# Last expert-gate build packed into half as many tiles, with row fills, low-part splits and tail loads rescheduled around it

A Trainium2 kernel in raw Bass, reviewed for correctness before it was run.

## The reference

~~~python
import math
import jax, jax.numpy as jnp
from jax import lax
import numpy as np
D_MODEL = 1024
BATCH = 1
SEQ = 512
DEPTH = 1
CHUNK = 64
EPS = 1e-6
NEG = -1e30
SWA_HEADS = 8
SWA_KV_HEADS = 2
SWA_HEAD_DIM = 64
SWA_WINDOW = 128
SWA_WINDOW_CHUNKS = SWA_WINDOW // CHUNK
MLA_HEADS = 8
MLA_Q_RANK = 256
MLA_KV_RANK = 128
MLA_NOPE_DIM = 64
MLA_ROPE_DIM = 32
MLA_V_DIM = 64
MLA_Q_BLOCK = 128
ROPE_THETA = 10000.0
SWA_Q_COLS = SWA_HEADS * SWA_HEAD_DIM
SWA_KV_COLS = SWA_KV_HEADS * SWA_HEAD_DIM
IN_COLS = SWA_Q_COLS + 2 * SWA_KV_COLS + MLA_Q_RANK + MLA_KV_RANK + MLA_ROPE_DIM
D_MIX = SWA_HEADS * SWA_HEAD_DIM + MLA_HEADS * MLA_V_DIM
PEER_HEADS = 8
PEER_N_KEYS = 128
PEER_N_EXPERTS = PEER_N_KEYS * PEER_N_KEYS
PEER_KEY_DIM = 128
PEER_TOPK = 16
PEER_TOKEN_BLOCK = 128
kernel_name = "hybrid_swa_mla_peer_adaln_block"
def rms_norm(x, g):
    xf = x.astype(jnp.float32)
    y = xf * lax.rsqrt(jnp.mean(xf * xf, axis=-1, keepdims=True) + EPS)
    return (y * g.astype(jnp.float32)).astype(x.dtype)
def rope(x, positions):
    d = x.shape[-1]
    freqs = ROPE_THETA ** (-jnp.arange(0, d, 2, dtype=jnp.float32) / d)
    ang = positions.astype(jnp.float32)[..., None] * freqs
    cos = jnp.cos(ang)[:, :, None, :]
    sin = jnp.sin(ang)[:, :, None, :]
    xf = x.astype(jnp.float32)
    x1, x2 = xf[..., : d // 2], xf[..., d // 2:]
    return jnp.concatenate([x1 * cos - x2 * sin, x1 * sin + x2 * cos], axis=-1).astype(x.dtype)
def alibi_slopes(n_heads):
    return jnp.exp2(-8.0 * jnp.arange(1, n_heads + 1, dtype=jnp.float32) / n_heads)
def swa_mixer(q, k, v, positions, q_norm, k_norm, sinks):
    B, S = q.shape[0], q.shape[1]
    NC = S // CHUNK
    G = SWA_HEADS // SWA_KV_HEADS
    W = SWA_WINDOW_CHUNKS
    q = rms_norm(q, q_norm).astype(jnp.float32) * (SWA_HEAD_DIM ** -0.5)
    k = rms_norm(k, k_norm).astype(jnp.float32)
    qc = q.reshape(B, NC, CHUNK, SWA_KV_HEADS, G, SWA_HEAD_DIM)
    def band(t):
        tc = t.reshape((B, NC, CHUNK) + t.shape[2:])
        pad = [(0, 0), (W - 1, 0)] + [(0, 0)] * (tc.ndim - 2)
        tp = jnp.pad(tc, pad)
        return jnp.concatenate([tp[:, j:j + NC] for j in range(W)], axis=2)
    kb = band(k)
    vb = band(v.astype(jnp.float32))
    pb = band(positions)
    scores = jnp.einsum('bcqkgd,bcskd->bckgqs', qc, kb)
    pq = positions.reshape(B, NC, CHUNK)
    dist = jnp.abs(pq[..., :, None] - pb[..., None, :]).astype(jnp.float32)
    slopes = alibi_slopes(SWA_HEADS).reshape(SWA_KV_HEADS, G)
    scores = scores - slopes[None, None, :, :, None, None] * dist[:, :, None, None]
    key_chunk = jnp.arange(NC)[:, None] - (W - 1) + jnp.arange(W * CHUNK)[None, :] // CHUNK
    valid = key_chunk >= 0
    scores = jnp.where(valid[None, :, None, None, None, :], scores, NEG)
    sink = sinks.astype(jnp.float32).reshape(SWA_KV_HEADS, G)[None, None, :, :, None, None]
    m = jnp.maximum(jnp.max(scores, axis=-1, keepdims=True), sink)
    p = jnp.exp(scores - m)
    denom = jnp.sum(p, axis=-1, keepdims=True) + jnp.exp(sink - m)
    o = jnp.einsum('bckgqs,bcskd->bcqkgd', p / denom, vb)
    return o.reshape(B, S, SWA_HEADS * SWA_HEAD_DIM)
def mla_mixer(c_q, c_kv, k_rope, positions, q_a_norm, kv_a_norm, w_uq, w_ukv, q_norm, k_norm):
    B, S = c_q.shape[0], c_q.shape[1]
    H = MLA_HEADS
    q = (rms_norm(c_q, q_a_norm) @ w_uq).reshape(B, S, H, MLA_NOPE_DIM + MLA_ROPE_DIM)
    q = jnp.concatenate([q[..., :MLA_NOPE_DIM], rope(q[..., MLA_NOPE_DIM:], positions)], axis=-1)
    kv = (rms_norm(c_kv, kv_a_norm) @ w_ukv).reshape(B, S, H, MLA_NOPE_DIM + MLA_V_DIM)
    k_nope, v = kv[..., :MLA_NOPE_DIM], kv[..., MLA_NOPE_DIM:]
    kr = rope(k_rope[:, :, None, :], positions)
    k = jnp.concatenate([k_nope, jnp.broadcast_to(kr, (B, S, H, MLA_ROPE_DIM))], axis=-1)
    q = rms_norm(q, q_norm).astype(jnp.float32) * ((MLA_NOPE_DIM + MLA_ROPE_DIM) ** -0.5)
    k = rms_norm(k, k_norm).astype(jnp.float32)
    v = v.astype(jnp.float32)
    outs = []
    for i in range(S // MLA_Q_BLOCK):
        start, end = i * MLA_Q_BLOCK, (i + 1) * MLA_Q_BLOCK
        s = jnp.einsum('bqhd,bkhd->bhqk', q[:, start:end], k[:, :end])
        q_chunk = (start + jnp.arange(MLA_Q_BLOCK)) // CHUNK
        k_chunk = jnp.arange(end) // CHUNK
        s = jnp.where(k_chunk[None, :] <= q_chunk[:, None], s, NEG)
        p = jax.nn.softmax(s, axis=-1)
        outs.append(jnp.einsum('bhqk,bkhd->bqhd', p, v[:, :end]))
    return jnp.concatenate(outs, axis=1).reshape(B, S, H * MLA_V_DIM)
def peer_ffn(h, w_query, sub_keys, u_table, v_table):
    B, S, D = h.shape
    T = B * S
    K = PEER_TOPK
    xt = h.reshape(T, D)
    q = (xt @ w_query).reshape(T, PEER_HEADS, 2, PEER_KEY_DIM // 2).astype(jnp.float32)
    s = jnp.einsum('thpd,hpnd->thpn', q, sub_keys.astype(jnp.float32))
    s_top, i_top = lax.top_k(s, K)
    cand = (s_top[:, :, 0, :, None] + s_top[:, :, 1, None, :]).reshape(T, PEER_HEADS, K * K)
    best, bi = lax.top_k(cand, K)
    ia, ib = bi // K, bi % K
    e = (jnp.take_along_axis(i_top[:, :, 0], ia, axis=-1) * PEER_N_KEYS
         + jnp.take_along_axis(i_top[:, :, 1], ib, axis=-1))
    g = jax.nn.softmax(best, axis=-1).astype(h.dtype)
    def block_fn(args):
        xb, eb, gb = args
        a = jax.nn.gelu(jnp.einsum('tkd,td->tk', u_table[eb], xb), approximate=False)
        return jnp.einsum('tk,tkd->td', gb * a, v_table[eb])
    nb = T // PEER_TOKEN_BLOCK
    y = lax.map(block_fn, (xt.reshape(nb, PEER_TOKEN_BLOCK, D),
                           e.reshape(nb, PEER_TOKEN_BLOCK, PEER_HEADS * K),
                           g.reshape(nb, PEER_TOKEN_BLOCK, PEER_HEADS * K)))
    return y.reshape(B, S, D)
def hybrid_layer(x, c, positions, w_ada, b_ada, norm1_g, norm2_g, w_in,
                 swa_q_norm, swa_k_norm, swa_sinks, mla_q_a_norm, mla_kv_a_norm,
                 mla_w_uq, mla_w_ukv, mla_q_norm, mla_k_norm, w_out,
                 peer_w_query, peer_sub_keys, peer_u, peer_v):
    B, S, D = x.shape
    ada = c @ w_ada + b_ada
    shift1, scale1, gate1, shift2, scale2, gate2 = [t[:, None, :] for t in jnp.split(ada, 6, axis=-1)]
    h = rms_norm(x, norm1_g) * (1.0 + scale1) + shift1
    z = h @ w_in
    o0 = SWA_Q_COLS
    o1 = o0 + SWA_KV_COLS
    o2 = o1 + SWA_KV_COLS
    o3 = o2 + MLA_Q_RANK
    o4 = o3 + MLA_KV_RANK
    q_a = z[..., :o0].reshape(B, S, SWA_HEADS, SWA_HEAD_DIM)
    k_a = z[..., o0:o1].reshape(B, S, SWA_KV_HEADS, SWA_HEAD_DIM)
    v_a = z[..., o1:o2].reshape(B, S, SWA_KV_HEADS, SWA_HEAD_DIM)
    out_a = swa_mixer(q_a, k_a, v_a, positions, swa_q_norm, swa_k_norm, swa_sinks)
    out_b = mla_mixer(z[..., o2:o3], z[..., o3:o4], z[..., o4:], positions,
                      mla_q_a_norm, mla_kv_a_norm, mla_w_uq, mla_w_ukv, mla_q_norm, mla_k_norm)
    mix = jnp.concatenate([out_a, out_b], axis=-1).astype(x.dtype) @ w_out
    x = x + gate1 * mix
    h2 = rms_norm(x, norm2_g) * (1.0 + scale2) + shift2
    x = x + gate2 * peer_ffn(h2, peer_w_query, peer_sub_keys, peer_u, peer_v)
    return x
def setup_inputs(seed: int = 0) -> dict:
    key = jax.random.key(seed)
    ks = jax.random.split(key, 24)
    f32 = jnp.float32
    L = DEPTH
    def nrm(k, shape, scale):
        return jax.random.normal(k, shape, f32) * scale
    def gain(k, shape):
        return 1.0 + 0.05 * jax.random.normal(k, shape, f32)
    x = jax.random.normal(ks[0], (BATCH, SEQ, D_MODEL), f32)
    c = jax.random.normal(ks[1], (BATCH, D_MODEL), f32)
    positions = (jnp.arange(SEQ, dtype=jnp.int32)[None, :]
                 + jax.random.randint(ks[2], (BATCH, 1), 0, 1024, dtype=jnp.int32))
    return {
        'x': x,
        'c': c,
        'positions': positions,
        'w_ada': nrm(ks[3], (L, D_MODEL, 6 * D_MODEL), 0.5 * D_MODEL ** -0.5),
        'b_ada': nrm(ks[4], (L, 6 * D_MODEL), 0.02),
        'norm1_g': gain(ks[5], (L, D_MODEL)),
        'norm2_g': gain(ks[6], (L, D_MODEL)),
        'w_in': nrm(ks[7], (L, D_MODEL, IN_COLS), D_MODEL ** -0.5),
        'swa_q_norm': gain(ks[8], (L, SWA_HEAD_DIM)),
        'swa_k_norm': gain(ks[9], (L, SWA_HEAD_DIM)),
        'swa_sinks': nrm(ks[10], (L, SWA_HEADS), 1.0),
        'mla_q_a_norm': gain(ks[11], (L, MLA_Q_RANK)),
        'mla_kv_a_norm': gain(ks[12], (L, MLA_KV_RANK)),
        'mla_w_uq': nrm(ks[13], (L, MLA_Q_RANK, MLA_HEADS * (MLA_NOPE_DIM + MLA_ROPE_DIM)), MLA_Q_RANK ** -0.5),
        'mla_w_ukv': nrm(ks[14], (L, MLA_KV_RANK, MLA_HEADS * (MLA_NOPE_DIM + MLA_V_DIM)), MLA_KV_RANK ** -0.5),
        'mla_q_norm': gain(ks[15], (L, MLA_NOPE_DIM + MLA_ROPE_DIM)),
        'mla_k_norm': gain(ks[16], (L, MLA_NOPE_DIM + MLA_ROPE_DIM)),
        'w_out': nrm(ks[17], (L, D_MIX, D_MODEL), D_MIX ** -0.5),
        'peer_w_query': nrm(ks[18], (L, D_MODEL, PEER_HEADS * PEER_KEY_DIM), D_MODEL ** -0.5),
        'peer_sub_keys': nrm(ks[19], (L, PEER_HEADS, 2, PEER_N_KEYS, PEER_KEY_DIM // 2), (PEER_KEY_DIM // 2) ** -0.5),
        'peer_u': nrm(ks[20], (L, PEER_N_EXPERTS, D_MODEL), D_MODEL ** -0.5),
        'peer_v': nrm(ks[21], (L, PEER_N_EXPERTS, D_MODEL), PEER_HEADS ** -0.5),
    }
def reference(x, c, positions, w_ada, b_ada, norm1_g, norm2_g, w_in,
              swa_q_norm, swa_k_norm, swa_sinks, mla_q_a_norm, mla_kv_a_norm,
              mla_w_uq, mla_w_ukv, mla_q_norm, mla_k_norm, w_out,
              peer_w_query, peer_sub_keys, peer_u, peer_v):
    for l in range(DEPTH):
        x = hybrid_layer(x, c, positions, w_ada[l], b_ada[l], norm1_g[l], norm2_g[l], w_in[l],
                         swa_q_norm[l], swa_k_norm[l], swa_sinks[l], mla_q_a_norm[l], mla_kv_a_norm[l],
                         mla_w_uq[l], mla_w_ukv[l], mla_q_norm[l], mla_k_norm[l], w_out[l],
                         peer_w_query[l], peer_sub_keys[l], peer_u[l], peer_v[l])
    return x
_drawn_inputs = setup_inputs
def setup_inputs(seed=0):
    import zlib
    import numpy as np
    out = dict(_drawn_inputs(seed))
    spreads = {}
    factors = {'norm1_g': 4.591,
     'swa_q_norm': 6.842,
     'swa_k_norm': 7.026,
     'mla_q_a_norm': 8.0,
     'mla_kv_a_norm': 4.289,
     'mla_q_norm': 8.0,
     'mla_k_norm': 8.0,
     'norm2_g': 5.47}
    for name, (base, spread) in spreads.items():
        noise = np.random.default_rng([zlib.crc32(name.encode()), seed]).standard_normal(out[name].shape)
        drawn = base * np.exp(spread * noise) if base else spread * noise
        out[name] = __import__('jax').numpy.asarray(drawn.astype(out[name].dtype))
    for name, factor in factors.items():
        out[name] = (out[name] * factor).astype(out[name].dtype)
    return out
~~~

## The kernel before

This version passed the check below.

Parts that the change does not touch are left out, as marked.

~~~python
import concourse.bass as bass
from concourse import mybir
from concourse.alu_op_type import AluOpType as ALU
from contextlib import ExitStack
F32 = mybir.dt.float32
F32R = mybir.dt.float32r
I32 = mybir.dt.int32
U32 = mybir.dt.uint32
ACT = mybir.ActivationFunctionType
X = mybir.AxisListType.X
P = 128
D = 1024
T = 512
KD = D // P
TT = T // P
EPS = 1e-6
NEG = -1e30
SH, SKV, SD = 8, 2, 64
SG = SH // SKV
MH, NOPE, ROPE, VD = 8, 64, 32, 64
QK = NOPE + ROPE
QRANK, KVRANK = 256, 128
IN_COLS = SH * SD + 2 * SKV * SD + QRANK + KVRANK + ROPE
Z_K = SH * SD
Z_V = Z_K + SKV * SD
Z_CQ = Z_V + SKV * SD
Z_CKV = Z_CQ + QRANK
Z_KR = Z_CKV + KVRANK
ROPE_THETA = 10000.0
PH, NK, KTOP, PD = 8, 128, 16, 64
NT = NK
HB = 4
CH = 512
DOT_BANKS = (7, 0)
TORD = (3, 2, 0, 1)
ND = TT - 1
XT = 32
XR = P // XT
TD = ND * P - XT
SLOTS = PH * KTOP
SU = SLOTS + SLOTS // XR
S0, SEARCH, GP, GB = 11, 17, 16, 4
NROWS = 7
NC = KTOP // 2 * (KTOP + 1)
MASKED = 1e33
PW = 260
PI2_A, PI2_B, PI2_C = 6.28125, 0.0019350051879882812, 3.019916050e-07
ROUND = 12582912.0
def slope(h):
    return 2.0 ** (-8.0 * (h + 1) / SH)
def build(nc, xT, c, positions, position_cols, w_ada, b_ada, norm1_g, norm2_g, w_in, swa_q_norm, swa_k_norm,
# ... lines 52 to 54 left out
    with ctx:
        def sem(name):
            return ctx.enter_context(nc.semaphore(name))
        BASE = 16512
        END = 229344
        def region(start, entries):
            out, at = [], start
            for name, shape, dt in entries:
# ... lines 63 to 66 left out
                at += (size + 31) // 32 * 32
            assert at <= END, (name, at - END)
            return out, at
        (res, ident, ones, iota, cT, b_cols, ada, g1, g2, gs, eps, spent, rms2), at0 = region(BASE, [
# ... lines 71 to 111 left out
        stages = {p: stage_few if TORD[p] == ND - 1 else stage for p in range(1, TT)}
        assert at_c == at2
        (qpT,), _ = region(at1, [("qpT", [P, PH, T], F32)])
        (h2hi, h2lo), at3 = region(at2, [("h2hi", [P, KD, T], F32R), ("h2lo", [P, KD, T], F32R)])
# ... lines 116 to 132 left out
        ohW, at_t = region(at_t, [(f"ohW{b}", [P, HB, P], F32) for b in range(2)])
        assert at_q <= at_t
        (wS, E, Ef, E2, wg, aa, cc, spread), at_t = region(at_t, [
            ("wS", [P, P], F32), ("E", [P, SLOTS], U32), ("Ef", [P, SLOTS], F32), ("E2", [P, SU - SLOTS], U32),
            ("wg", [P, SU], F32), ("aa", [P, SU], F32), ("cc", [P, SU], F32), ("spread", [P, XT], F32)])
        at_c = max(at_t, at_a)
        at4 = at_c
        raw, at4 = region(at4, [(f"raw{b}", [P, D], F32) for b in range(3)])
# ... lines 141 to 154 left out
        (y_tok,), at_y = region(at_t, [("y_tok", [P, D], F32)])
        assert at_y <= at_a
        assert at5 <= at_t - 2 * SLOTS * 4 - 4 * (3 * SU + 2 * XT)
        ps = ctx.enter_context(nc.psum_tensor("ps", [P, 8, 512], F32))
        ada_ps = ps[:, 7, 0:6 * KD]
        sixf = ps[:, 1, 0:2 * SLOTS].rearrange("p (a h k) -> p a h k", a=2, h=PH)
        first_ps = ps[:, 2, 0:SLOTS].rearrange("p (h k) -> p h k", h=PH)
        qr_ps, past_ps = (ps[:, 2, a * SLOTS:(a + 1) * SLOTS].rearrange("p (h k) -> p h k", h=PH) for a in (1, 2))
        eR = ps[:, 2, 3 * SLOTS:3 * SLOTS + PH]
        gates = {p: nc.dram_tensor(f"gates{p}", (P, NT, stages[p].shape[2]), F32).ap() for p in range(1, TT - 1)}
        gelus = nc.dram_tensor("gelus", (NT, P, TD), F32).ap()
        x1 = nc.dram_tensor("x1", (P, KD, T), F32).ap()
        more = nc.dram_tensor("more", (2, XT, SLOTS), F32).ap()
        keys = nc.dram_tensor("keys", (TT, P, 2 * PH * NK), F32).ap()
# ... lines 169 to 246 left out
        ohw_ready = sem("ohw_ready")
        w_ready = sem("w_ready")
        oh_used = sem("oh_used")
        g_sb = sem("g_sb")
        g_out = sem("g_out")
# ... lines 252 to 292 left out
        for kind, j, at in (("ada", 2, 0), ("ada", 3, 1), ("ada", 0, 3), ("ada", 1, 4), ("in", 1, 2), ("in", 2, 0), ("in", 0, 1),
                            ("ada", 4, 3), ("ada", 5, 4), ("ada", 8, 3), ("ada", 9, 4), ("out", 0, 2), ("out", 1, 0),
                            ("ada", 6, 5), ("ada", 7, 5), ("query", 0, 2), ("query", 1, 0), ("ada", 10, 5), ("ada", 11, 5)):
            place[kind, j] = len(chunks)
            chunks.append((kind, weights_of[kind], j, min(CH, weights_of[kind].shape[1] - j * CH)))
            slot.append((at, uses[at]))
            uses[at] += 1
# ... lines 300 to 310 left out
        def ada_rows(j):
            at = T * (1 + direct.index(j))
            return pb[:].rearrange("p a j k -> p (a j k)")[0:1, at:at + CH]
        def chunk(n):
            at = slot[n][0]
            return ring[at][:] if at < 3 else spare[at - 3]
        NSMALL = 8
        units = [("s", b, None, g) for b in range(TT) for g in range(SG)] + \
                [("m", b, h, 0) for b in range(TT) for h in range(MH)]
        NU = len(units)
        NSU = TT * SG
        def out_bank(u):
            return 3 * (u // 2 % 2) + 3 if u >= NSU else 3 * (u % 2) + 3
        def score_bank(u, half):
            return (0, 1, 2, 7)[2 * (u % 2) + half]
        def heads_of(kind):
            return 2 if kind == "s" else 1
        def key_tiles(kind, b):
            if kind == "s":
                return [b] if b == 0 else [b - 1, b]
            return list(range(b + 1))
        def p_view(u, kind):
            if kind == "s":
                return pb[:, u % 4, :, :]
            return pb[:, u % 4, :, :].rearrange("p j k -> p (j k)")[:, 0:512].unsqueeze(1)
        def pt_slots(kind, b):
            if kind == "s":
                return [(2 * j + kb - (b - 1), j, (kb - (b - 1)) * P, kb) for kb in key_tiles(kind, b) for j in range(2)]
            return [(kb, 0, kb * P, kb) for kb in key_tiles(kind, b)]
        parts = {("out", 0): (whi0, wlo2), ("out", 1): (whi1, wlo0), ("query", 0): (whi0, wlo2), ("query", 1): (whi1, wlo0)}
        HT = T // 2
        LAST_MIX = ((KD - 2, 0, 2), (KD - 1, 0, 3), (KD - 2, 1, 4), (KD - 1, 1, 1))
        NMIX = KD - 2 + len(LAST_MIX)
        def half_of(half):
            return slice(half * HT, (half + 1) * HT)
        z_order = (1, 2, 0)
        def z_bank(q):
            return q % 6 if q < 2 * TT else 6
        groups_of = {p: (P - XT if TORD[p] == ND - 1 else P) // HB for p in range(1, TT)}
        GROUPS_A_TILE = {p: 2 if p < TT - 1 else 1 for p in range(1, TT)}
        first_group = {p: sum(groups_of[e] for e in range(1, p)) for p in range(1, TT + 1)}
        search_at, build_at = {0: 0}, {}
        for p in range(1, TT):
            search_at[p] = S0 if p == 1 else build_at[p - 1] + groups_of[p - 1] // GROUPS_A_TILE[p - 1]
            build_at[p] = search_at[p] + SEARCH
        building = {}
        for p in range(1, TT):
            for quad in range(groups_of[p]):
                building.setdefault(build_at[p] + quad // GROUPS_A_TILE[p], (p, []))[1].append(quad)
        tail_at = build_at[TT - 1] + groups_of[TT - 1] // GROUPS_A_TILE[TT - 1]
        assert tail_at < NT - 4
        FILL, PAUSES, LAST = {1: 10, 2: 12, 3: 12}, 15, NT - 4
        turn_at = build_at[TT - 1] + 15
        rows_at, done = {}, FILL[1]
        for n in sorted(building):
            p = building[n][0]
            if n == build_at[p] and p > 1:
                done += FILL[p]
            if p < TT - 1:
                rows_at[n] = 3 if (n - build_at[p]) % 4 == 3 else 2
            elif n == turn_at - 1:
                rows_at[n] = SLOTS - done
            else:
                rows_at[n] = 0 if n == turn_at else min(2, SU - done)
            done += rows_at[n]
            assert n != turn_at or done == SLOTS
        assert done == SU
        row_step = []
        for p in range(1, TT):
            row_step += [search_at[p] + 2 + j * PAUSES // FILL[p] for j in range(FILL[p])]
            row_step += [n for n in sorted(building) if building[n][0] == p for _ in range(rows_at[n])]
        sums_at = [j * LAST // SU for j in range(SU)]
        more_at = tail_at + 3
        row_step += [NT + n for n in sums_at]
        assert len(row_step) == 2 * SU
        own_low = list(range(build_at[TT - 1] + 3, tail_at, 3))
        def low_done(m):
            mine = sum(o <= m for o in own_low)
            return (own_lo, mine) if m in own_low else (u_lo, m + 1 - mine)
        D_LAST = tuple(range(KD // 2, KD)) + tuple(range(KD // 2))
        assert [(2 * SU - j) % NROWS for j in (7, 6)] == [5, 6]
        x_tok = ps[:, 4:6, :].rearrange("p a c -> p (a c)")
        v_rows = v_tiles.rearrange("n p d -> (n p) d")
        def group(p, c):
            return first_group[p] + c
        NGROUPS = first_group[TT]
        assert all(g % 2 == 0 for g in first_group.values())
        def dense(of, k):
            return of[:, k, 0:TD]
        def gathered(of):
            return of[:, :, ND * P:T]
        def gathered_more(of):
            return of[:, :, TD:ND * P].unsqueeze(3).to_broadcast([P, KD, XT, XR])
        block = ctx.enter_context(nc.Block())
        @block.sync
        def _(sp):
            def load_chunk(n):
                at, before = slot[n]
                if before:
                    sp.wait_ge(chunk_used[at], before)
                _, w, j, cols = chunks[n]
                sp.dma_start(chunk(n)[:, :, 0:cols],
                             w[:, j * CH:j * CH + cols].rearrange("(k p) n -> p k n", p=P)).then_inc(chunk_in[at], 16)
            sp.dma_start(cT[:], c).then_inc(c_in, 16)
            sp.dma_start(res[:], xT).then_inc(x_in, 16)
            load_chunk(0)
            load_chunk(1)
            for n in range(2, place["out", 1]):
                load_chunk(n)
            sp.wait_ge(mt_ps, 4 * TT)
            load_chunk(place["out", 1])
            sp.wait_ge(o_sb, NU)
            for n in range(place["ada", 6], place["ada", 10]):
                load_chunk(n)
            sp.wait_ge(mix_ps, NMIX)
            sp.dma_start(skT[:], sub_keys).then_inc(sk_in, 16)
            def load_tile(m):
                if 3 <= m < NT + 3:
                    sp.wait_ge(*low_done(m - 3))
                elif m >= NT + 3:
                    sp.wait_ge(v_lo, m - NT - 2)
                src = u_tiles[m] if m < NT else v_tiles[m - NT]
# ... lines 433 to 438 left out
            load_chunk(place["ada", 11])
            load_tile(2)
            for m in range(3, 6):
                load_tile(m)
            for p in range(1, TT):
                sp.wait_ge(s_copied, p + 1)
                sp.dma_start(keys[p], sout[p][:].rearrange("p a n -> p (a n)")).then_inc(s_out[p], 16)
            def send_gates(p, part):
                sp.wait_ge(g_sb, first_group[p + 1] + 2)
                part_ = slice(part * (NT // GP), (part + 1) * (NT // GP))
                sp.dma_start(gates[p][:, part_, :], stages[p][:, part_, :]).then_inc(g_out, 16)
            def load_weights(n):
                if n >= 4:
                    sp.wait_ge(c_mul, n - 3)
                if n % GB == 0:
                    b = n // GB
                    for p in range(1, TT - 1):
                        sp.dma_start(gate[b % 2][:, TORD[p], :, 0:stages[p].shape[2]], gates[p][:, n:n + GB, :]).then_inc(gate_in[b % 2], 16)
                sp.wait_ge(a_out[n % 2], 16 * (n // 2 + 2))
                sp.dma_start(act_in[n % 4][:, 0:TD], gelus[n]).then_inc(act_back[n % 4], 16)
            for m in range(6, NT + 2):
                load_tile(m)
                for p in range(1, TT):
                    if m == (6 if p == 1 else build_at[p - 1] + 3):
                        sp.wait_ge(s_free, p)
                        sp.wait_ge(s_out[p], 16)
                        sp.dma_start(s[:].rearrange("p a n -> p (a n)"), keys[p]).then_inc(s_in, 16)
                for p in range(2, TT):
                    if 0 <= m - 4 - search_at[p] < GP:
                        send_gates(p - 1, m - 4 - search_at[p])
                if m == build_at[1] + 6:
                    sp.wait_ge(more_ready, 1)
                    sp.dma_start(more[0], Ef[P - XT:P, :]).then_inc(more_out, 16)
                    sp.dma_start(more[1], IJW[P - XT:P, 2, :, :].rearrange("p h k -> p (h k)")).then_inc(more_out, 16)
                if m == build_at[1] + 8:
                    sp.wait_ge(more_out, 32)
                    sp.dma_start(E2[:].bitcast(F32), more[0].rearrange("t (r k) -> (t r) k", r=XR)).then_inc(more_in, 16)
                    sp.dma_start(wg[:, SLOTS:SU], more[1].rearrange("t (r k) -> (t r) k", r=XR)).then_inc(more_in, 16)
                if m == tail_at:
                    sp.wait_ge(w_ready, TT - 1)
                    sp.wait_ge(g_out, 16 * GP * (ND - 1))
                    for n in range(4):
                        load_weights(n)
            for n in range(NT):
                if n + 2 < NT:
                    load_tile(NT + n + 2)
                if n + 4 < NT:
                    load_weights(n + 4)
            sp.wait_ge(x1_out, 16)
            sp.wait_ge(row_used, 2 * SU - 5)
            sp.dma_start(res[:, KD // 2:KD, :], x1[:, KD // 2:KD, :]).then_inc(x1_in[0], 16)
            sp.wait_ge(row_used, 2 * SU)
            sp.dma_start(res[:, 0:KD // 2, :], x1[:, 0:KD // 2, :]).then_inc(x1_in[1], 16)
            for i, d in enumerate(D_LAST):
                sp.wait_ge(y_sb, i + 1)
                sp.dma_start(outT[d], res[:, d, :]).then_inc(out_done, 16)
            sp.wait_ge(out_done, 16 * KD)
        @block.gpsimd
        def _(pool):
            nc.gpsimd.memset(eps[:], EPS).then_inc(eps_ready, 1)
            nc.gpsimd.memset(ones[:], 1.0).then_inc(const, 1)
            nc.gpsimd.iota(iota[:], pattern=[[1, P]], base=0, channel_multiplier=0,
                           allow_small_or_imprecise_dtypes=True).then_inc(const, 1)
            nc.gpsimd.memset(ident[:], 0.0).then_inc(pool_step, 1)
            pool.wait_ge(pool_step, 1)
            nc.gpsimd.affine_select(out=ident[:], in_=ident[:], compare_op=ALU.not_equal, fill=1.0, base=0,
                                    pattern=[[-1, P]], channel_multiplier=1).then_inc(const, 1)
            def sum_squares(out, squares, ready, done, count):
                for k in range(1, count):
                    pool.wait_ge(ready, k + 1)
                    if k > 1:
                        pool.wait_ge(done, k - 1)
                    nc.gpsimd.tensor_tensor(out, squares[:, 0, :] if k == 1 else out, squares[:, k, :], ALU.add).then_inc(done, 1)
            for tt in range(TT):
                mk = heads(tt)[:, MH:2 * MH, :]
                if tt < TT - 1:
                    pool.wait_ge(up_sb, 2 * tt + 2)
                nc.gpsimd.tensor_copy(mk[:, :, NOPE:QK],
                                      z[:, tt, Z_KR:Z_KR + ROPE].unsqueeze(1).to_broadcast([P, MH, ROPE]))
# ... lines 518 to 524 left out
            def gather(g):
# ... lines 526 to 529 left out
                if g >= NROWS:
                    pool.wait_ge(row_used, g - NROWS + 1)
                if g == SLOTS:
                    pool.wait_ge(more_in, 32)
                table, slot_ = (u_rows, g) if g < SU else (v_rows, g - SU)
                at = E[:, slot_:slot_ + 1] if slot_ < SLOTS else E2[:, slot_ - SLOTS:slot_ - SLOTS + 1]
                nc.gpsimd.indirect_dma_start(rows[g % NROWS], None, table,
                                             bass.IndirectOffsetOnAxis(ap=at, axis=0)).then_inc(row_in[g % NROWS], 16)
            g = 0
            for m in range(NT):
                if m not in own_low:
                    low_u(m)
                most = g + (1 if m < build_at[1] else 3)
                while g < min(2 * SU, most) and (row_step[g - NROWS] <= m - 2 if g >= NROWS else m >= S0 + 3 + g):
                    gather(g)
                    g += 1
            while g < 2 * SU:
                gather(g)
                g += 1
        @block.scalar
        def _(act):
# ... lines 551 to 703 left out
            def copy_pt(u):
                kind, b, _, _ = units[u]
                act.wait_ge(pt_ps, u + 1)
                if u >= 3:
                    act.wait_ge(o_ps, u - 2)
                slots_ = slice(0, 4) if kind == "s" and b > 0 else slice(1, 4, 2) if kind == "s" else slice(0, b + 1)
                nc.scalar.activation(pt[:, u % 3, slots_, :], ps[:, 4 + u % 2, :].rearrange("p (s q) -> p s q", q=P)[:, slots_, :],
                                     ACT.Copy).then_inc(pt_sb, 1)
# ... lines 712 to 772 left out
            def high(m):
                act.wait_ge(t_in[m % 3], 16 * (m // 3 + 1))
                if 3 <= m < NT + 3:
                    act.wait_ge(a_ps, m - 2)
                elif m >= NT + 3:
                    act.wait_ge(y_ps, m - NT - 2)
                nc.scalar.activation(hi[m % 3][:], raw[m % 3][:], ACT.Copy).then_inc(t_hi, 1)
# ... lines 780 to 804 left out
            def weigh_one_hot(p, c):
                q = group(p, c)
                half = q % 2
                if c == 0:
                    act.wait_ge(w_ready, p)
                act.wait_ge(eq_ready, q + 1)
                for t in range(HB):
# ... lines 812 to 814 left out
            def copy_gates(p, c):
                q, col = group(p, c), c * HB
                half = q % 2
                act.wait_ge(oh_used, q + 3)
                nc.scalar.activation(stages[p][:, :, col:col + HB],
                                     ps[:, 2 + half, :].rearrange("p (t i) -> p i t", t=HB), ACT.Copy).then_inc(g_sb, 1)
# ... lines 821 to 832 left out
            for n in range(NT):
                if n >= 1:
                    high(n + 2)
                if n in building:
                    p, cs = building[n]
                    for c in cs:
                        weigh_one_hot(p, c)
                    gelu(n)
                    if n == build_at[p] and p == 1:
                        act.wait_ge(s_out[1], 16)
                        act.wait_ge(s_out[3], 16)
                    if n == build_at[p] and p >= 2:
                        act.wait_ge(g_out, 16 * GP * (p - 1))
                    for c in cs:
                        copy_gates(p, c)
                    continue
                if n == more_at:
                    act.wait_ge(row_used, SU)
                    nc.scalar.activation(ps[:, 1, 0:SU], aa[:], ACT.Gelu).then_inc(aa_gelu, 1)
                gelu(n)
                if n == tail_at:
                    copy_resident(0)
                    copy_resident(1)
                if n >= NT - 2:
                    high_c(n - (NT - 2))
                for p in range(TT):
                    if n == search_at[p] + (9 if p == 0 else 14):
                        weights(p)
            high_c(2)
            for n in range(NT):
                if n + 2 < NT:
                    high(NT + n + 2)
                if n % GB == GB - 1 and n + 5 < NT:
                    copy_resident((n + 5) // GB)
                if n + 3 < NT:
                    high_c(n + 3)
        @block.tensor
        def _(pe):
# ... lines 871 to 888 left out
            def modulation_turned(j):
# ... lines 890 to 898 left out
                pe.sem_inc(chunk_used[slot[place["ada", j]][0]], 1)
            pe.sem_inc(oh_used, 2)
            pe.wait_ge(const, 3)
            pe.wait_ge(c_in, 16)
# ... lines 903 to 912 left out
            def z_tile(n, tt, between=None):
# ... lines 914 to 917 left out
                if q >= 2 * TT:
                    pe.wait_ge(z_sb, max(q, 6))
                elif q >= 6:
                    pe.wait_ge(z_sb, q - 5)
                cols = chunks[at][3]
                for k in range(KD):
                    if q == 0:
                        pe.wait_ge(h_ready, k + 1)
                    if k == KD // 2 and between is not None:
                        between()
                    last = nc.tensor.matmul(ps[:, z_bank(q), 0:cols], hT[:, k, tt * P:(tt + 1) * P],
# ... lines 929 to 988 left out
            def scores(u):
# ... lines 990 to 992 left out
                if 2 <= u < NSU + 3:
                    pe.wait_ge(biased, min(u - 1, NSU))
                if u >= NSU:
                    pe.wait_ge(exp_done, u - 2)
# ... lines 997 to 1034 left out
            def values_of_two(u):
                kind, b, sub, j0 = units[u]
                pe.wait_ge(pt_sb, u + 2)
                pe.wait_ge(o_sb, max(u - 2, NSU - 1))
                for kb in range(b + 1):
                    for half in range(2):
# ... lines 1041 to 1062 left out
            def product(out, key, at, hi_of, lo_of):
# ... lines 1064 to 1068 left out
                return last
            def product4(key, hi_of, lo_of, hi_ready, lo_ready, w_count, done):
                whi, wlo = parts[key]
                for k in range(KD):
# ... lines 1073 to 1079 left out
                for j in range(4):
                    for k in range(KD):
                        last = nc.tensor.matmul(ps[:, j, :], wlo[:, k, j * P:(j + 1) * P], hi_of(k), start=False, stop=(k == KD - 1))
                    last.then_inc(done, 1)
            pe.wait_ge(w_hi, 1)
            product4(("out", 0), lambda k: oThi[:, k, :], lambda k: oTlo[:, k, :], o_hi, o_split, 1, mix_ps)
# ... lines 1086 to 1131 left out
            for half in range(2):
                for k in range(KD):
# ... lines 1134 to 1138 left out
                    for j in (2, 3, 0, 1):
                        if half == 0 and k == 0 and j == 1:
                            pe.wait_ge(x1_ready, NMIX)
                        nc.tensor.matmul(ps[:, j, half_of(half)], whi[:, k, j * P:(j + 1) * P], h2hi[:, k, half_of(half)],
                                         start=(half == 0 and k == 0), stop=False, skip_group_check=True)
                    pe.wait_ge(h2_split, half * KD + k + 1)
                    for j in (2, 3, 0, 1):
# ... lines 1146 to 1182 left out
            pe.wait_ge(s_copied, TT - 1)
            def turn_tokens(part, done):
                pe.wait_ge(x_cols, done)
                if done == 1:
                    pe.wait_ge(s_copied, TT)
                else:
                    pe.wait_ge(row_used, SLOTS)
                for k in range(KD):
                    cols = slice(k * P, (k + 1) * P)
# ... lines 1192 to 1203 left out
            def token_gates(p, c):
# ... lines 1205 to 1209 left out
                for t in range(HB):
                    last = nc.tensor.matmul(ps[:, 2 + half, t * P:(t + 1) * P], ohJ[half][:, t, :], ohW[half][:, t, :],
                                            start=True, stop=True)
                last.then_inc(oh_used, 1)
            def turn_slots(p):
                pe.wait_ge(ijw_ready, p)
# ... lines 1216 to 1218 left out
            for n in range(NT):
                if n in building:
                    p, cs = building[n]
                    if n == build_at[p]:
                        turn_slots(p)
                    if n == turn_at:
                        turn_tokens(y_tok, 2)
                    dot(n)
# ... lines 1227 to 1232 left out
            def mix(n):
# ... lines 1234 to 1236 left out
                if n == 0:
                    pe.wait_ge(g_sb, NGROUPS + 2)
                for d in (1, 2, 3, 6, 7, 4, 5, 0) if n == 0 else range(KD):
                    if n == 0 and d == 7:
                        pe.wait_ge(gelu_done, NT + 1)
                    if n == 0 and d == 4:
                        pe.wait_ge(row_used, SU)
                    if n == 0 and d == 0:
                        pe.wait_ge(gelu_done, NT + 2)
                    cols = slice(d * P, (d + 1) * P)
# ... lines 1247 to 1255 left out
            for d in D_LAST:
# ... lines 1257 to 1263 left out
                if d == D_LAST[0]:
                    pe.wait_ge(row_used, 2 * SU)
                    pe.wait_ge(spread_ready, 1)
                nc.tensor.transpose(ps[:, d, ND * P:T], y_tok[:, cols], ident[:])
                nc.tensor.matmul(ps[:, d, TD:ND * P], y_more[:, cols], spread[:], start=True, stop=True).then_inc(y_ps, 1)
        @block.vector
        def _(dve):
# ... lines 1271 to 1349 left out
            settled(nc.vector.tensor_scalar(ang[:, :, 0, :], ang[:, :, 0, :], 1.5707963267948966, None, ALU.add))
            nc.vector.tensor_scalar(ang, ang, 3.1415925, -3.1415925, ALU.min, ALU.max).then_inc(ang_ready, 1)
            for b in range(TT):
                k0 = 0 if b else P
                settled(nc.vector.tensor_scalar(distm[:, b, k0:256], posk[:, (b - 1) * P + k0:(b + 1) * P],
                                                posqf[:, b:b + 1], None, ALU.subtract))
                settled(nc.vector.scalar_tensor_tensor(out=distm[:, b, k0:256], in0=distm[:, b, k0:256], scalar=-1.0,
                                                       in1=distm[:, b, k0:256], op0=ALU.mult, op1=ALU.max))
                if b:
                    nc.vector.memset(distm[0:64, b, 0:64], MASKED)
# ... lines 1360 to 1436 left out
            def bias_and_max(u):
# ... lines 1438 to 1442 left out
                if kind == "s":
                    k0 = 256 - nk
                    for j in range(2):
                        last = nc.vector.tensor_tensor_reduce(out=pb[:, u % 4, j, 1 + k0:257], in0=ps[:, score_bank(u, j), 256 + k0:512],
                                                              in1=distm[:, b, k0:256], scale=slope(j * SG + j0),
                                                              scalar=pb[:, u % 4, j, 257:258], op0=ALU.add, op1=ALU.min,
                                                              accum_out=nm[:, u % 4, j:j + 1])
                    last.then_inc(biased, 1)
                else:
                    settled(nc.vector.memset(ps[0:64, u % 3, b * P + 64:(b + 1) * P], NEG))
                    nc.vector.tensor_reduce(nm[:, u % 4, 0:1], ps[:, u % 3, 0:nk], X, ALU.max, negate=True).then_inc(biased, 1)
            def scale_probs(u):
                kind, b, _, _ = units[u]
# ... lines 1456 to 1463 left out
            def copy_out(u):
                kind, b, sub, j0 = units[u]
                cols = slice(b * P, (b + 1) * P)
                if kind == "s":
                    dve.wait_ge(o_ps, u + 1)
                    nc.vector.tensor_copy(oT[:, j0, cols], ps[:, out_bank(u), 0:P]).then_inc(o_sb, 1)
                elif sub % 2:
                    dve.wait_ge(o_ps, u + 1)
                    nc.vector.tensor_copy(oT[:, 4 + sub // 2, cols], ps[:, out_bank(u), 0:P]).then_inc(o_sb, 2)
            assert all(u % SG == units[u][3] for u in range(NSU))
            settled(nc.vector.tensor_scalar(pb[:, :, :, 257], sinks[:].rearrange("p (j g) -> p g j", g=SG), -1.0, None, ALU.mult))
            bias_and_max(0)
# ... lines 1476 to 1554 left out
            def top16(vals, idx, lists, n, pause):
# ... lines 1556 to 1560 left out
                for a in range(n):
                    last = nc.vector.max(vals(a)[:, 0:8], lists(a))
                settled_after_pause(last)
                for a in range(n):
# ... lines 1565 to 1569 left out
                for a in range(n):
                    last = nc.vector.max(vals(a)[:, 8:16], lists(a))
                settled_after_pause(last)
                for a in range(n):
                    last = nc.vector.max_index(idx(a)[:, 8:16], vals(a)[:, 8:16], lists(a))
                settled_after_pause(last)
            def row_dot(g):
                if g == SLOTS:
                    dve.wait_ge(x_tok_ready, 2)
                dve.wait_ge(row_in[g % NROWS], 16 * (g // NROWS + 1))
# ... lines 1580 to 1582 left out
            def search(p, pause):
# ... lines 1584 to 1598 left out
                if p >= 2:
                    dve.wait_ge(oh_used, first_group[p] + 2)
                    dve.wait_ge(g_sb, first_group[p] + 2)
                nc.vector.tensor_copy(sixf, six[:])
# ... lines 1603 to 1635 left out
                pause()
                out = wg[:, 0:SLOTS].rearrange("p (h k) -> p h k", h=PH) if p == 0 else IJW[:, 2, :, :]
                return tt_(out, eW[:], eR.unsqueeze(2).to_broadcast([P, PH, KTOP]), ALU.mult)
            def one_hot(p, c):
                q, col = group(p, c), c * HB
                half = q % 2
                dve.wait_ge(oh_used, q + 1)
                each = iota[:].unsqueeze(1).to_broadcast([P, HB, P])
                tt_(eqI[:, half, :, :], each, ps[:, 6, col:col + HB].unsqueeze(2).to_broadcast([P, HB, P]), ALU.is_equal)\
                    .then_inc(eq_ready, 1)
                tt_(ohJ[half][:], each, ps[:, 6, P + col:P + col + HB].unsqueeze(2).to_broadcast([P, HB, P]), ALU.is_equal)\
                    .then_inc(oh_ready, 1)
            tt_(x_part[:].rearrange("p (k c) -> p k c", k=KD), gathered(h2hi).bitcast(F32), gathered(h2lo).bitcast(F32), ALU.add)\
                .then_inc(x_cols, 1)
            settled(search(0, lambda: None))
            def expert_numbers():
                return nc.vector.scalar_tensor_tensor(out=Ef[:].rearrange("p (h k) -> p h k", h=PH), in0=IJW[:, 0, :, :], scalar=float(NK),
                                                      in1=IJW[:, 1, :, :], op0=ALU.mult, op1=ALU.add)
            settled(expert_numbers())
            nc.vector.tensor_copy(E[:], Ef[:]).then_inc(e_ready, 1)
            settled(nc.vector.memset(aa[:], 0.0))
            nc.vector.tensor_reduce(spread[:], ident[:].rearrange("p (t r) -> p t r", r=XR), X, ALU.add).then_inc(spread_ready, 1)
            g = 0
            def low_u(m):
                dve.wait_ge(t_hi, m + 1)
                tt_(lo[m % 3][:], raw[m % 3][:], hi[m % 3][:].bitcast(F32), ALU.subtract).then_inc(own_lo, 1)
            def fill(count):
                nonlocal g
                for _ in range(count):
                    row_dot(g)
                    g += 1
            for p in range(1, TT):
                pauses = 0
                def pause():
                    nonlocal pauses
                    fill((pauses + 1) * FILL[p] // PAUSES - pauses * FILL[p] // PAUSES)
                    pauses += 1
                search(p, pause).then_inc(ijw_ready, 1)
                assert pauses == PAUSES
                dve.wait_ge(ijw_ps, p)
                nc.vector.tensor_copy(wS[:], ps[:, 6, 2 * P:3 * P]).then_inc(w_ready, 1)
                for n in sorted(building):
                    if building[n][0] != p:
                        continue
                    for c in building[n][1]:
                        one_hot(p, c)
                    if n == build_at[1]:
                        settled(expert_numbers())
                        nc.vector.tensor_copy(Ef[:].bitcast(U32), Ef[:]).then_inc(more_ready, 1)
                    if n + 1 in own_low:
                        low_u(n + 1)
                    if n == turn_at - 3:
                        tt_(y_tok[:].rearrange("p (k t r) -> p k t r", k=KD, r=XR), gathered_more(h2hi).bitcast(F32),
                            gathered_more(h2lo).bitcast(F32), ALU.add).then_inc(x_cols, 1)
                    fill(rows_at[n])
            assert g == SU
            def weigh(n):
                b, r = n // GB, n % GB
                dve.wait_ge(gate_in[b % 2], 16 * (TT - 2) * (b // 2 + 1))
                dve.wait_ge(act_back[n % 4], 16 * (n // 4 + 1))
                if n == 0:
                    dve.wait_ge(g_sb, NGROUPS + 2)
                if r == 0:
                    dve.wait_ge(resident, b + 1)
                if n >= 2:
                    dve.wait_ge(c_lo, n - 1)
                tt_(cf[n % 2][:].rearrange("p (a t) -> p a t", t=P), act_in[n % 4][:].rearrange("p (a t) -> p a t", t=P),
                    gate[b % 2][:, :, r, :], ALU.mult).then_inc(c_mul, 1)
            def low_c(n):
                dve.wait_ge(c_hi, n + 1)
                tt_(clo[n % 4][:], cf[n % 2][:, 0:TD], chi[n % 4][:].bitcast(F32), ALU.subtract).then_inc(c_lo, 1)
            def low_v(n):
                m = NT + n
                dve.wait_ge(t_hi, m + 1)
                tt_(lo[m % 3][:], raw[m % 3][:], hi[m % 3][:].bitcast(F32), ALU.subtract).then_inc(v_lo, 1)
            def row_sum(n):
                g = SU + n
                dve.wait_ge(row_in[g % NROWS], 16 * (g // NROWS + 1))
                dve.wait_ge(cc_ready, 1)
                if n == SLOTS:
                    dve.wait_ge(a_ps, NT)
                row, y = rows[g % NROWS], y_tok if n < SLOTS else y_more
                if n in (0, SLOTS):
                    nc.vector.tensor_scalar(y[:], row, cc[:, n:n + 1], None, ALU.mult).then_inc(row_used, 1)
                else:
# ... lines 1721 to 1729 left out
            dve.wait_ge(more_in, 32)
            tt_(cc[:], ps[:, 1, 0:SU], wg[:], ALU.mult).then_inc(cc_ready, 1)
            weigh(0)
            weigh(1)
# ... lines 1734 to 1755 left out
def kernel(**inputs):
# ... lines 1757 to 1783 left out
    args = {n: nc.dram_tensor(f"in_{n}", v.shape, mybir.dt.from_np(v.dtype), kind="ExternalInput").ap()
            for n, v in sent.items()}
    args["outT"] = nc.dram_tensor("out_T", (KD, P, T), F32, kind="ExternalOutput").ap()
# ... lines 1787 to 1790 left out
~~~

## The change

The third token block's gate build now handles two groups of four tokens per expert tile, as the other two blocks already do, so it ends at tile 105 instead of 121. The row dot products left over move into the plain tiles behind the build, at two and one per tile in turn. The Vector engine's own share of the low-part splits moves there as well. The loads of gate and activation buffers for the second pass now start at tile 106, once every one-hot group has been consumed.

~~~diff
--- before.py
+++ after.py
@@ -346,9 +346,9 @@
         z_order = (1, 2, 0)
         def z_bank(q):
             return q % 6 if q < 2 * TT else 6
         groups_of = {p: (P - XT if TORD[p] == ND - 1 else P) // HB for p in range(1, TT)}
-        GROUPS_A_TILE = {p: 2 if p < TT - 1 else 1 for p in range(1, TT)}
+        GROUPS_A_TILE = {p: 2 for p in range(1, TT)}
         first_group = {p: sum(groups_of[e] for e in range(1, p)) for p in range(1, TT + 1)}
         search_at, build_at = {0: 0}, {}
         for p in range(1, TT):
             search_at[p] = S0 if p == 1 else build_at[p - 1] + groups_of[p - 1] // GROUPS_A_TILE[p - 1]
@@ -359,32 +359,34 @@
                 building.setdefault(build_at[p] + quad // GROUPS_A_TILE[p], (p, []))[1].append(quad)
         tail_at = build_at[TT - 1] + groups_of[TT - 1] // GROUPS_A_TILE[TT - 1]
         assert tail_at < NT - 4
         FILL, PAUSES, LAST = {1: 10, 2: 12, 3: 12}, 15, NT - 4
-        turn_at = build_at[TT - 1] + 15
-        rows_at, done = {}, FILL[1]
-        for n in sorted(building):
-            p = building[n][0]
-            if n == build_at[p] and p > 1:
-                done += FILL[p]
-            if p < TT - 1:
-                rows_at[n] = 3 if (n - build_at[p]) % 4 == 3 else 2
-            elif n == turn_at - 1:
-                rows_at[n] = SLOTS - done
-            else:
-                rows_at[n] = 0 if n == turn_at else min(2, SU - done)
-            done += rows_at[n]
-            assert n != turn_at or done == SLOTS
+        turn_at = build_at[TT - 1] + 14
+        rows_at, done = {}, 0
+        for p in range(1, TT):
+            done += FILL[p]
+            for n in range(build_at[p], search_at[p + 1] if p + 1 < TT else NT):
+                if n == turn_at - 1:
+                    rows_at[n] = SLOTS - done
+                elif n == turn_at:
+                    rows_at[n] = 0
+                elif n in building:
+                    rows_at[n] = 3 if (n - build_at[p]) % 4 == 3 else 2
+                else:
+                    rows_at[n] = min(2 - (n - tail_at) % 2, SU - done)
+                done += rows_at[n]
+                assert n != turn_at or done == SLOTS
+                assert rows_at[n] >= 0
         assert done == SU
         row_step = []
         for p in range(1, TT):
             row_step += [search_at[p] + 2 + j * PAUSES // FILL[p] for j in range(FILL[p])]
-            row_step += [n for n in sorted(building) if building[n][0] == p for _ in range(rows_at[n])]
+            row_step += [n for n in range(build_at[p], search_at[p + 1] if p + 1 < TT else NT) for _ in range(rows_at[n])]
         sums_at = [j * LAST // SU for j in range(SU)]
-        more_at = tail_at + 3
+        more_at = max(n for n in rows_at if rows_at[n]) + 1
         row_step += [NT + n for n in sums_at]
         assert len(row_step) == 2 * SU
-        own_low = list(range(build_at[TT - 1] + 3, tail_at, 3))
+        own_low = list(range(tail_at + 2, NT - 4, 3))
         def low_done(m):
             mine = sum(o <= m for o in own_low)
             return (own_lo, mine) if m in own_low else (u_lo, m + 1 - mine)
         D_LAST = tuple(range(KD // 2, KD)) + tuple(range(KD // 2))
@@ -474,9 +476,9 @@
                     sp.wait_ge(more_out, 32)
                     sp.dma_start(E2[:].bitcast(F32), more[0].rearrange("t (r k) -> (t r) k", r=XR)).then_inc(more_in, 16)
                     sp.dma_start(wg[:, SLOTS:SU], more[1].rearrange("t (r k) -> (t r) k", r=XR)).then_inc(more_in, 16)
                 if m == tail_at:
-                    sp.wait_ge(w_ready, TT - 1)
+                    sp.wait_ge(oh_used, NGROUPS + 2)
                     sp.wait_ge(g_out, 16 * GP * (ND - 1))
                     for n in range(4):
                         load_weights(n)
             for n in range(NT):
@@ -1673,12 +1675,10 @@
                 search(p, pause).then_inc(ijw_ready, 1)
                 assert pauses == PAUSES
                 dve.wait_ge(ijw_ps, p)
                 nc.vector.tensor_copy(wS[:], ps[:, 6, 2 * P:3 * P]).then_inc(w_ready, 1)
-                for n in sorted(building):
-                    if building[n][0] != p:
-                        continue
-                    for c in building[n][1]:
+                for n in range(build_at[p], search_at[p + 1] if p + 1 < TT else NT):
+                    for c in building[n][1] if n in building else []:
                         one_hot(p, c)
                     if n == build_at[1]:
                         settled(expert_numbers())
                         nc.vector.tensor_copy(Ef[:].bitcast(U32), Ef[:]).then_inc(more_ready, 1)
~~~

## The check

The check is the build for the chip, then a run in the instruction-level simulator with its race detector on. The run must end, and the outputs must be finite and agree with the reference within bounds. The ways it can end:

A. it passes
B. a data race: two accesses to the same memory (SBUF, PSUM or DRAM) that nothing orders, a PSUM bank conflict among them
C. a semaphore race: a wait that different increments can meet, or an increment or clear that is not ordered with a wait and can change what the wait sees
D. deadlock or hang: instructions wait on each other for ever, whether the build finds the cycle, the simulator stops, or the run times out
E. NaN or inf turns up in an output or on the way
F. wrong values: finite, but they differ from the reference by more than the check allows
G. a read of memory that was never written or still holds another tile's data, or an access out of bounds
H. the build refuses the kernel: no space, an operand or instruction that the hardware rules do not allow, or a check of the builder such as low-precision accumulation
I. the chip stops the program with an error

## The review, before the run

**Schedule numbers.** `groups_of` is 24, 32, 32, so `NGROUPS` is 88. `build_at` is 28, 57, 90. Block 3 now builds in tiles 90 to 105, so `tail_at` is 106 and `turn_at` is 104.

**Rows.**
- Block 1 takes 10+27 rows and block 2 takes 12+36, so `done` is 85. Block 3's search brings it to 97.
- Tiles 90 to 102 add 29, giving 126. Tile 103 adds `SLOTS - done` = 2, giving 128, and tile 104 adds 0, so the assert at `turn_at` holds.
- Tile 105 adds 3. Tiles 106 to 124 add 2,1,2,1,…,2 = 29, giving 160.
- `more_at` is 125 and `row_step` has 320 entries. All the asserts pass.

**Low parts.** `own_low` is 108, 111, …, 123. The Vector loop now runs to n = 127, so each `low_u(n + 1)` is issued. `low_done` counts both producers from the same list. Safe.

**Second token turn.** `turn_tokens(y_tok, 2)` at tile 104 needs `row_used` 128, reached in Vector step 103, and `x_cols` 2, from step 101. Row 128 waits `x_tok_ready` 2 in step 105. Safe.

**Gathers.** Pool stays within three per tile and looks back seven rows. Each gather needs only Scalar progress behind the Vector step that consumes it. Safe.

**One-hot halves and stage.** Two groups a tile is already the pattern for blocks 1 and 2. `one_hot` waits `oh_used` q+1 and `copy_gates` waits q+3. Reuse of the stage is held by `g_out`. No new race is visible.

**Least trusted: the new wait on the sync queue.** At m = 106 the queue runs `load_tile(106)` and then `sp.wait_ge(oh_used, NGROUPS + 2)`, which is 90. `oh_used` starts at 2 (`pe.sem_inc(oh_used, 2)`) and gains one per `token_gates`. The wait therefore needs groups 86 and 87, which belong to tile 105 (`building[105]` is block 3, quads 30 and 31).

Those two products read `ohW`, which the Scalar engine writes in `weigh_one_hot`. In the Scalar loop, each iteration runs `high(n + 2)` before `weigh_one_hot`. At n = 105 that is `high(107)`, which waits `t_in[2]` for 16·36 = 576, the 36th load on that semaphore: tile 107.

Tile 107 is loaded by the sync loop's next iteration, m = 107, behind the wait. No other place loads it. The cycle is:
- sync waits for `oh_used` 90 before it loads tile 107;
- Scalar waits for tile 107 before it weighs groups 86 and 87;
- TensorE waits for their `ohW`, so `oh_used` stops at 88.

The engine queues run in program order, so nothing can slip past. Vector can finish its one-hots for tile 105, but that does not advance `oh_used`.

The old wait, `w_ready` 3, was met just before tile 90's build, far ahead of its place at m = 122, so it had no such coupling. `send_gates` also waits on finished builds, but it starts at `search_at[p] + 4`, several loads past the build's end. The new wait lacks that lead: Scalar runs two tiles ahead on loads, so the wait would have to sit at m = 107 or later, after tile 107's load.

**Aliasing.** `oh_used` 90 implies that all searches and one-hot products have ended, so as a guard for `gate` and `act_in` over the build buffers it is stronger than before. The ordering is sound; only its place in the queue is wrong.

**Numerics, shapes, uninitialised reads.** No operand shape or dtype changes. The row dot products are only re-timed.

The stall comes in the first pass, before any output is written. Nothing earlier in the run looks newly racy.

A 3%, B 2%, C 1%, D 91%, E 0.5%, F 1%, G 0.5%, H 1%, I 0%.

Forecast: D.

## The result

The version deadlocked.

~~~text
DeadlockException: Deadlock detected!
simulate(): machine quiescent with 18 timeline(s) still parked — deadlock:
  core 0 I-10908: parked on SemWait { wait: SyncWait { sync_type: semaphore, id: 188, ant_name: Some("ohw_ready"), wait_mode: sem_ge_imm, wait_value: Some(87), wait_reg: None }, receive_overhead_ns: 12 }
  core 0 I-17199: parked on SemWait { wait: SyncWait { sync_type: semaphore, id: 226, ant_name: Some("t_hi"), wait_mode: sem_ge_imm, wait_value: Some(109), wait_reg: None }, receive_overhead_ns: 7 }
  core 0 I-17201: parked on DeviceAcquire { device: Engine { engine: DVE, component: WAIT_STAGE }, role: OTHER, parts: DeviceParts { mask: 65535, mode: 0 } }
  core 0 I-17203: parked on DeviceAcquire { device: Engine { engine: DVE, component: WAIT_STAGE }, role: OTHER, parts: DeviceParts { mask: 65535, mode: 0 } }
  core 0 I-17205: parked on DeviceAcquire { device: Engine { engine: DVE, component: WAIT_STAGE }, role: OTHER, parts: DeviceParts { mask: 65535, mode: 0 } }
  core 0 I-17207: parked on DeviceAcquire { device: Engine { engine: DVE, component: WAIT_STAGE }, role: OTHER, parts: DeviceParts { mask: 65535, mode: 0 } }
  core 0 I-17209: parked on DeviceAcquire { device: Engine { engine: DVE, component: WAIT_STAGE }, role: OTHER, parts: DeviceParts { mask: 65535, mode: 0 } }
  core 0 I-17211: parked on DeviceAcquire { device: Engine { engine: DVE, component: WAIT_STAGE }, role: OTHER, parts: DeviceParts { mask: 65535, mode: 0 } }
  core 0 I-17213: parked on DeviceAcquire { device: Engine { engine: DVE, component: WAIT_STAGE }, role: OTHER, parts: DeviceParts { mask: 65535, mode: 0 } }
  core 0 I-17215: parked on DeviceAcquire { device: Engine { engine: DVE, component: WAIT_STAGE }, role: OTHER, parts: DeviceParts { mask: 65535, mode: 0 } }
  core 0 I-17223: parked on DeviceAcquire { device: Engine { engine: DVE, component: ISSUE_QUEUE }, role: OTHER, parts: DeviceParts { mask: 65535, mode: 0 } }
  core 0 I-2072: parked on SemWait { wait: SyncWait { sync_type: semaphore, id: 226, ant_name: Some("t_hi"), wait_mode: sem_ge_imm, wait_value: Some(108), wait_reg: None }, receive_overhead_ns: 35 }
  core 0 I-2075: parked on DeviceAcquire { device: Engine { engine: Pool, component: WAIT_STAGE }, role: OTHER, parts: DeviceParts { mask: 65535, mode: 0 } }
  core 0 I-4891: parked on SemWait { wait: SyncWait { sync_type: semaphore, id: 225, ant_name: Some("t_in2"), wait_mode: sem_ge_imm, wait_value: Some(576), wait_reg: None }, receive_overhead_ns: 4 }
  core 0 I-516: parked on SemWa
~~~

## The repair

A later version passed the same check. Against the failing version:

~~~diff
--- before.py
+++ after.py
@@ -470,20 +470,20 @@
                         send_gates(p - 1, m - 4 - search_at[p])
                 if m == build_at[1] + 6:
                     sp.wait_ge(more_ready, 1)
                     sp.dma_start(more[0], Ef[P - XT:P, :]).then_inc(more_out, 16)
                     sp.dma_start(more[1], IJW[P - XT:P, 2, :, :].rearrange("p h k -> p (h k)")).then_inc(more_out, 16)
                 if m == build_at[1] + 8:
                     sp.wait_ge(more_out, 32)
                     sp.dma_start(E2[:].bitcast(F32), more[0].rearrange("t (r k) -> (t r) k", r=XR)).then_inc(more_in, 16)
                     sp.dma_start(wg[:, SLOTS:SU], more[1].rearrange("t (r k) -> (t r) k", r=XR)).then_inc(more_in, 16)
-                if m == tail_at:
-                    sp.wait_ge(oh_used, NGROUPS + 2)
+                if m == tail_at + 4:
+                    sp.wait_ge(w_ready, TT - 1)
                     sp.wait_ge(g_out, 16 * GP * (ND - 1))
                     for n in range(4):
                         load_weights(n)
             for n in range(NT):
                 if n + 2 < NT:
                     load_tile(NT + n + 2)
                 if n + 4 < NT:
                     load_weights(n + 4)
             sp.wait_ge(x1_out, 16)
~~~

## Why

**Numbers.** `groups_of` is 24, 32 and 32, so `NGROUPS` is 88 and `first_group[3]` is 56. With two groups a tile, `build_at[3]` is 90 and `tail_at` is 106. Tile 105 builds quads 30 and 31, which are groups 86 and 87.

**The fault.** In the Sync queue's loop, trip m = 106 runs `load_tile(106)` and then `sp.wait_ge(oh_used, NGROUPS + 2)`, a wait for 90. `load_tile(107)` comes after it, in trip m = 107. In the Scalar loop, trip n = 105 first runs `high(n + 2)`, which is `high(107)`, and only then `weigh_one_hot` for groups 86 and 87.

`high(107)` waits `t_in[2]` for 16·(107 // 3 + 1) = 576. `oh_used` begins at 2 and gains one per `token_gates`, so it reaches 90 only after group 87.

The cycle:
- Sync waits for `oh_used` 90 and therefore has not issued the load of tile 107.
- Scalar waits for that load and therefore has not weighed group 86.
- TensorE waits for that weighing, so `oh_used` stands at 2 + 86 = 88.

**The tool's lines.**
- `t_in2`, 576, is `high(107)` on Scalar.
- `ohw_ready`, 87, fits TensorE at group 86. The lines that increment and await it are left out, so this is inferred from the count.
- `t_hi`, 108, fits Pool in `low_u(107)`, whose lines are left out.
- `t_hi`, 109, is Vector in its own `low_u(108)`, reached in step 107. Its one-hots for tile 105 were therefore already issued.

The print ends inside `I-516: parked on SemWa`, so Sync's own wait is not visible. The code still points to it. `load_tile(107)` itself needs `u_lo` 105, and Pool has passed 104, 105 and 106. The next wait in the same branch, `g_out` 512, concerns sends issued by m = 92. That wait and the `a_out` waits of `load_weights` stand behind the `oh_used` wait, which cannot be met while `oh_used` stands at 88, so the `oh_used` wait is what holds back `load_tile(107)`.

**Where the fault lies in the change.** It lies in the new wait, not in the denser build. With one group a tile, `tail_at` would be 122, group 87 would sit in tile 121, and `high(123)` would stand before it. The same wait at m = 122 would close the same cycle (not run).

**The repair.** It alters two lines:
- `sp.wait_ge(w_ready, TT - 1)` replaces the `oh_used` wait. Vector raises `w_ready` to 3 before its step for tile 90, so nothing there needs tile 107.
- `if m == tail_at + 4:` moves the branch to m = 110, after the loads of tiles 107 to 110.

Either line alone removes this cycle by the counts above; neither was run alone. Together they remove the dependency rather than hide it, and the later version passed. The `g_out` wait and the four `load_weights` calls are only carried along. The new row schedule, `own_low` and `more_at` stand unchanged and have no part in the fault.

**Not settled.** In the printed lines, the repaired branch no longer orders the weight loads after the last one-hot products. `load_tile(110)` needs `u_lo` 108, which reaches back to `high(107)`, and that precedes the weighing of groups 86 and 87. Whether `gate` or `act_in` overlays anything those products still use depends on layout lines left out. The race detector reported nothing in the passing run. Whether the shift by four is needed for that reason is not shown.

## On a chip

The fault would hang a chip too, because the cycle is made of semaphore waits in program order and does not come from a rule of the checker. The Trainium skill's page on debugging hangs names an unsatisfiable set of semaphore waits as a usual cause, and its DMA page says that a wait is served on the issuing sequencer before dispatch, so the load behind it would not go out. No run on a chip is shown.

## The review in hindsight

The review was right in cause and letter. The deciding step was to set each queue's order beside the other: "each iteration runs `high(n + 2)` before `weigh_one_hot`", and tile 107 "is loaded by the sync loop's next iteration, m = 107, behind the wait".

Its predicted numbers match the tool's: 576 on `t_in[2]`, and `oh_used` stopped at 88, which agrees with a wait for 87 on `ohw_ready`. It also foresaw that Vector would get past its one-hots for tile 105.

Its remark that the wait "would have to sit at m = 107 or later" agrees with the repair's move to m = 110. The repair also went back to `w_ready`, so the stronger guard that the review called sound was not needed for the later version to pass.

## What to carry to other kernels

When a wait is added or strengthened in a queue that also issues loads, list the loads that stand behind it and find the first consumer of each. If the awaited event, or any work it depends on, comes after one of those consumers in any engine's program order, the kernel deadlocks. Where an engine takes its tiles ahead of the work it does in the same trip, the wait must stand at least that many loads after the trip that produces the event. Replacing a wait that was met long before with one met at the last moment deserves this count even if its place hardly moves.
